# Modulated block with S5 scan, Hyena convolution and gated feed-forward network

A Trainium2 kernel in raw Bass, and a series of changes to it. Each change is traced through the code, then its result is given.

Each engine runs its own program inside one `nc.Block`, and semaphores order every hand-over between the programs; the Pool engine first presets many of them, so that the first use of a buffer finds it free. SP, Pool and Activation queues move weights, tables and intermediates by DMA, while the PE accumulates products in the eight banks `ps[0]` to `ps[7]`, with weights split into a high and a low part. The filter network, the normalisation sums and the modulation rows are computed first, then the input products, the S5 scan with its readout, the Hyena spectrum, the merge and the feed-forward part. In the S5 readout `replicas` prepares `BB` and `XR`, `taps` fills a PSUM bank, `toeplitz` copies it to `TL`, and `chunk_outputs` multiplies with the states, pair by pair over `NPAIR` = 32 pairs. SBUF tensors are placed at fixed offsets, many of them on bytes that earlier tensors used.

## The inputs

The reference program's inputs, by name, type and shape:

~~~text
x: float32 [1, 512, 2048]
c: float32 [1, 2048]
ctx: float32 [1, 256, 2048]
c_ctx: float32 [2048]
w_ada: float32 [1, 2048, 12288]
b_ada: float32 [1, 12288]
norm_mix: float32 [1, 2048]
w_in: float32 [1, 2048, 8192]
s5_a_re: float32 [1, 2, 64, 64]
s5_a_im: float32 [1, 2, 64, 64]
s5_log_dt: float32 [1, 2, 64]
s5_b_re: float32 [1, 2, 64, 64, 16]
s5_b_im: float32 [1, 2, 64, 64, 16]
s5_c_re: float32 [1, 2, 64, 16, 64]
s5_c_im: float32 [1, 2, 64, 16, 64]
s5_d: float32 [1, 1024]
w_glu: float32 [1, 1024, 4096]
hy_conv_w: float32 [1, 3, 3072]
hy_conv_b: float32 [1, 3072]
hy_f1_w: float32 [1, 33, 64]
hy_f1_b: float32 [1, 64]
hy_f1_freq: float32 [1, 64]
hy_f2_w: float32 [1, 64, 64]
hy_f2_b: float32 [1, 64]
hy_f2_freq: float32 [1, 64]
hy_f3_w: float32 [1, 64, 2048]
hy_decay: float32 [1, 2, 1024]
hy_bias: float32 [1, 1024]
w_hy_out: float32 [1, 1024, 2048]
w_out: float32 [1, 2048, 2048]
norm_ffn: float32 [1, 2048]
w_ffn_in: float32 [1, 2048, 11264]
w_ffn_out: float32 [1, 5632, 2048]
norm_f: float32 [2048]
~~~

## The kernel

This version passes the check below. Parts that the changes do not touch are left out, as marked.

~~~python
import math
from contextlib import contextmanager
import numpy as np
import concourse.bass as bass
from concourse import mybir
P = 128
D = 2048
SEQ = 512
CTX = 256
GRID = 64
S5W = 1024
HYW = 1024
STATE = 64
GROUP = 16
HID = 64
BANDS = 16
POSD = 1 + 2 * BANDS
DFF = 5632
EPS = 1e-6
KT = D // P
ST = S5W // P
NPAIR = S5W // 32
NDQ = 2 * NPAIR
CH = 8
NC_CTX = CTX // CH
NC_LAT = SEQ // CH
NCH = NC_CTX + NC_LAT
UNIT = KT * P
QTILES = DFF // P // 4
UNIT2 = QTILES * P
N_ADA = 96
N_ADA0 = 32
U_IN = 0
U_TAB = 64
U_MRG = 68
U_OUT = 100
U_FFN = 116
U_QUARTER = 2 * QTILES + KT
V_NM, V_NF, V_NO, V_C, V_CC, V_BADA = 0, 16, 32, 48, 64, 80
# ... lines 40 to 42 left out
ALU = mybir.AluOpType
ACT = mybir.ActivationFunctionType
MUL, ADD, SUB = ALU.mult, ALU.add, ALU.subtract
MAGIC = 12582912.0
# ... lines 47 to 49 left out
PI_SAFE = 3.1415925
class Chain:
    def __init__(self, eng, sem):
        self.eng, self.sem, self.base, self.k = eng, sem, 0, 0
    def mark(self, ins):
        ins.then_inc(self.sem, 1)
        self.k += 1
    def wait(self):
        self.eng.wait_ge(self.sem, self.base + self.k)
    def link(self, ins):
        self.mark(ins)
        self.wait()
    @contextmanager
    def loop(self, lo, hi, marks):
        start = self.base + self.k
        with self.eng.Fori(lo, hi) as i:
            self.base, self.k = start + (i - lo) * marks, 0
            yield i
            assert self.k == marks, (self.k, marks)
        self.base, self.k = start + (hi - lo) * marks, 0
def block_kernel(nc, vecs_d, w_as_d, w_am_d, w_ar_d, w_in_d, w_glu_d, w_hy_d, w_out_d, w_fi_d, w_fo_d, x_d, ctx_d,
# ... lines 71 to 74 left out
    def at(name, off_kb, shape, dt=F32):
        return nc.alloc_sbuf_tensor_at(name, shape, dt, offset=base + int(off_kb * kb))
# ... lines 77 to 108 left out
    T = [at(f"tmp{j}", 16 + 2 * j, [P, 512]) for j in range(16)]
# ... lines 110 to 112 left out
    hc_hi = at("hc_hi", 126, [P, KT, CTX], F32R)
    hc_lo = at("hc_lo", 142, [P, KT, CTX], F32R)
    gst = [at(f"gate_st{j}", 158 + 2 * j, [P, SEQ]) for j in range(2)]
    zx1 = at("zx1", 162, [P, SEQ])
    ada1 = [at(f"ada1_{j}", 166 + 4 * j, [P, 1024]) for j in range(2)]
    acc1 = at("acc1", 174, [P, 1024])
    u_ch = at("u_ch", 182, [P, ST, CTX + SEQ])
    uh = at("uh", 126, [P, ST, SEQ])
    x0z = at("x0z", 142, [P, ST, SEQ])
    X = at("states", 62, [P, NCH, 2, NDQ])
    s5b = at("s5b", 110, [P, NDQ, 2, GROUP])
    s5c = at("s5c", 118, [P, NDQ, 2, GROUP])
    U4 = at("u4", 158, [P, NPAIR, (CTX + SEQ) // 4])
    bbar = at("bbar", 182, [P, NDQ, 2, 32])
    BL = [at(f"b_lam{d}", 16 + 2 * d, [P, 2, CH, 32]) for d in range(2)]
    MT = [at(f"m_in{d}", 20 + 2 * d, [P, 4, P]) for d in range(2)]
    prod = [at(f"prod{j}", 24 + 1.25 * j, [P, 2, CH + 1, GROUP]) for j in range(4)]
    CL = [[at(f"c_lam{j}{d}", (30, 16, 198, 110)[j] + 2.5 * d, [P, 2, CH + 1, 32]) for d in range(2)] for j in range(4)]
    BB = [[at(f"b_rep{par}{d}", 35 + 2 * par + d, [P, 2, 4, 32]) for d in range(2)] for par in range(2)]
    TL = [at(f"toeplitz{par}", 39 + 2 * par, [P, 2, CH, 32]) for par in range(2)]
    rec = at("rec", 44, [P, 2, 2, NDQ])
    XR = [at(f"states_back{j}", 43 + 0.5 * j, [P, 2, NC_LAT]) for j in range(2)]
    bt = [at(f"bt{j}", 24 + 2 * j, [P, NPAIR, GROUP]) for j in range(4)]
    y_ch = at("y_ch", 94, [P, ST, SEQ])
    yg_hi = at("yg_hi", 62, [P, ST, SEQ], F32R)
    yg_lo = at("yg_lo", 78, [P, ST, SEQ], F32R)
    uT_hi = at("uT_hi", 94, [P, 4, 512], F32R)
    uT_lo = at("uT_lo", 102, [P, 4, 512], F32R)
    tf_hi = at("tf_hi", 158, [P, 2, 4, 512], F32R)
    tf_lo = at("tf_lo", 174, [P, 2, 4, 512], F32R)
    tg_hi = at("tg_hi", 110, [P, 2, 4, 512], F32R)
# ... lines 144 to 162 left out
    ps = [nc.alloc_psum_tensor(f"ps{j}", [P, 512], F32) for j in range(8)]
# ... lines 164 to 166 left out
    s5a = at("s5a", 32, [P, 3, NDQ])
    feats = at("feats", 36, [POSD, SEQ])
    f1w = at("f1w", 38, [POSD, HID])
    f2w = at("f2w", 38.5, [HID, HID])
    fpar = at("fpar", 39, [HID, 4])
    pwt = at("pow_b_tmp", 39.5, [P, 2, CH, NPAIR])
    pw = at("pow_tmp", 42, [P, 2, CH + 1, NDQ])
    def sem(name):
        return nc.alloc_semaphore(name)
    s_vec, s_par, s_filt, s_tabf, s_x, s_ctx = (sem(n) for n in
        ("vec_loaded", "s5a_loaded", "filter_loaded", "tabf_loaded", "x_loaded", "ctx_loaded"))
    s_pos = sem("postab_loaded")
    as_in = [sem(f"ada_shift_loaded{j}") for j in range(4)]
    am_in = [sem(f"ada_scale_loaded{j}") for j in range(2)]
    as_used, am_used, ada1_used = sem("ada_shift_used"), sem("ada_scale_used"), sem("ada1_used")
    as_red, am_row, am_ps = sem("shift_reduced"), sem("scale_rows_ready"), sem("scale_psum")
    s_rs, c_mod, cv_, ch_, cl_ = (sem(n) for n in
        ("ctx_rstd_ready", "mod_coef_ready", "hc_ready", "hc_hi_ready", "hc_lo_ready"))
    ada1_in = [sem(f"ada1_loaded{j}") for j in range(2)]
    w_in = [sem(f"w_loaded{j}") for j in range(2)]
    w_hi, w_lo, w_used = sem("w_hi_ready"), sem("w_lo_ready"), sem("w_used")
    dch, ach, pch = sem("dve_chain"), sem("act_chain"), sem("pool_chain")
    s_silu = sem("silu_c_ready")
    acc1_red = sem("ada1_acc_reduced")
    s_h1p, s_h1a, s_h1 = sem("filter_psum"), sem("filter_arg"), sem("filter_sin")
    f3_ps, f3_free, s_win, s_tap = sem("f3_psum"), sem("f3_free"), sem("window_ready"), sem("taps_ready")
    s_absd = sem("decay_abs")
    kf_ps, kf_free = sem("kf_psum"), sem("kf_evac")
# ... lines 195 to 205 left out
    u4a, u4d = sem("u4_act"), sem("u4_dve")
    bl_rd = [sem(f"blam_ready{d}") for d in range(2)]
    cl_rd = [sem(f"clam_ready{d}") for d in range(2)]
    bl_tr, mt_rd, xs_ps, xs_ev = (sem(n) for n in ("blam_transposed", "m_in_ready", "x_psum", "x_stored"))
    rec_dn = sem("scan_done")
    s_bneg, s_zero = sem("s5b_conjugated"), sem("s5_tables_cleared")
    bb_rd, l_ps, tl_a, tl_d, y_ps, y_ev = (sem(n) for n in
        ("brep_ready", "taps_psum", "toepl_act", "toepl_dve", "y_psum", "y_stored"))
    ych, ycd, gel, ygh, ygl = (sem(n) for n in ("ych_act", "ych_dve", "gelu_ready", "yg_hi_ready", "yg_lo_ready"))
    tab_h, tab_l = sem("tab_hi_ready"), sem("tab_lo_ready")
    ut_ps, ut_h, ut_l = sem("uT_psum"), sem("uT_hi_ready"), sem("uT_lo_ready")
    pq_ps, pq_ev, k_in = sem("spec_psum"), sem("spec_free"), [sem(f"kf_in{j}") for j in range(2)]
    yv, yh, yl = sem("Y_ready"), sem("Y_hi_ready"), sem("Y_lo_ready")
    cv_ps, cv_free, ov, oh, ol = (sem(n) for n in ("conv_psum", "conv_free", "hyo_ready", "hyo_hi_ready", "hyo_lo_ready"))
    gt_in = [sem(f"gates_loaded{j}") for j in range(2)]
    m_sg, m_free, m_sum, m_hi, m_lo = (sem(n) for n in
        ("glu_sigmoid", "merge_free", "merged_ready", "merged_hi_ready", "merged_lo_ready"))
    xa_in = [sem(f"xacc_loaded{j}") for j in range(4)]
    o_free = sem("out_free")
# ... lines 225 to 229 left out
    o_rd, s_out = sem("out_ready"), sem("out_stored")
    def halves(tensor, ri, idx0, idx1):
        return [tensor[64 * g:64 * g + 64, ri, idx0:idx1, 16 * g:16 * g + 16] for g in range(2)]
    gates_v = gates_d.rearrange("(g m) p t -> g m p t", g=2)
    with nc.Block() as block:
        @block.sync
        def _(sp):
            sp.dma_start(vecs[:, :], vecs_d).then_inc(s_vec, 16)
            sp.dma_start(ident[:, :], ident_d).then_inc(s_vec, 16)
            sp.dma_start(s5a[:, :, :], s5a_d).then_inc(s_par, 16)
            sp.dma_start(feats[:, :], feats_d).then_inc(s_filt, 16)
            sp.dma_start(f1w[:, :], f1w_d).then_inc(s_filt, 16)
            sp.dma_start(f2w[:, :], f2w_d).then_inc(s_filt, 16)
            sp.dma_start(fpar[:, :], fpar_d).then_inc(s_filt, 16)
            sp.dma_start(f3w[0:HID, :], f3w_d).then_inc(s_filt, 16)
            sp.dma_start(decay[:, :], decay_d.to_broadcast([P, 2 * HYW])).then_inc(s_filt, 16)
            for s in range(2):
                sp.dma_start(tab_f[:, s, :, :], tabs_d[s].rearrange("p (t k) -> p t k", t=4)).then_inc(s_tabf, 16)
# ... lines 248 to 297 left out
            for g in range(4):
                sp.wait_ge(o_rd, 4 * (g + 1))
                sp.dma_start(out_d[4 * g:4 * g + 4].rearrange("k p t -> p k t"),
                             xacc[:, 4 * g:4 * g + 4, :]).then_inc(s_out, 16)
            sp.wait_ge(s_out, 64)
        @block.gpsimd
        def _(pool):
            for s, n in ((as_used, 4), (am_used, 2), (w_used, 2), (u_fa, 2), (u_fd, 2), (hy_free, 2), (g_free, 2), (m_free, 2), (o_free, 2),
                         (fa_free, 1), (fd_free, 2), (s_squ, 2), (f3_free, 1),
                         (ada1_used, 1), (bl_tr, 2), (mt_rd, 2), (xs_ps, 2), (xs_ev, 2), (l_ps, 2), (y_ps, 4), (tl_a, 2),
                         (tl_d, 2), (y_ev, 2), (ft_rd, 1), (g_st[0], 16), (g_st[1], 16)):
                pool.sem_inc(s, n)
            chain = Chain(pool, pch)
            link = chain.link
            tt, ts = pool.tensor_tensor, pool.tensor_scalar
            pool.memset(ones[:, :], 1.0).then_inc(s_cmod, 1)
            for g in range(4):
                pool.dma_start(x_raw[:, 4 * g:4 * g + 4, :], x_d[:, 4 * g:4 * g + 4, :]).then_inc(s_x, 16)
            pool.dma_start(postab[:, :, :], postab_d).then_inc(s_pos, 16)
            pool.dma_start(c_raw[:, :, :], ctx_d).then_inc(s_ctx, 16)
            for g in range(4):
                pool.wait_ge(s_xp, 4 * g + 4)
                pool.dma_start(xp_d[:, 4 * g:4 * g + 4, :], x_raw[:, 4 * g:4 * g + 4, :]).then_inc(s_xpo, 16)
            pool.wait_ge(s_rs, 1)
            for k in range(KT):
                ins = tt(c_raw[:, k, :], c_raw[:, k, :], rs_c[:, :], MUL)
            link(ins)
            for st in range(8):
                f, cs = st // 2, st % 2
                pool.wait_ge(kf_free, st + 1)
                for half in range(2):
                    pool.dma_start(kf_d[f, cs, :, 512 * half:512 * half + 512],
                                   T[12 + 2 * (st % 2) + half][:, :]).then_inc(kf_out[st % 2], 16)
            pool.wait_ge(c_mod, 1)
            for i in range(KT // 2):
                for b in range(2):
                    k = 2 * i + b
                    ts(T[10 + b][:, 0:CTX], c_raw[:, k, :], mul_c[:, k:k + 1], mod_c[:, k:k + 1],
                       MUL, ADD).then_inc(cv_, 1)
                for b in range(2):
                    k = 2 * i + b
                    pool.wait_ge(ch_, k + 1)
                    tt(hc_lo[:, k, :], T[10 + b][:, 0:CTX], hc_hi[:, k, :].bitcast(F32), SUB).then_inc(cl_, 1)
                pool.wait_ge(cl_, 2 * i + 2)
            for e in range(2):
                pool.dma_start(ada1[e][:, :], w_ar_d[e]).then_inc(ada1_in[e], 16)
            with pool.Fori(1, 64) as g:
                for e in range(2):
                    pool.wait_ge(ada1_used, 2 * g + e)
                    pool.dma_start(ada1[e][:, :], w_ar_d[2 * g + e]).then_inc(ada1_in[e], 16)
            pool.wait_ge(w_used, 2 + U_TAB)
            pool.dma_start(s5b[:, :, :, :], s5b_d).then_inc(s_bc, 16)
            pool.dma_start(s5c[:, :, :, :], s5c_d).then_inc(s_bc, 16)
            pool.wait_ge(s_bc, 32)
            link(ts(s5b[:, :, 1, :], s5b[:, :, 1, :], -1.0, None, MUL))
            pool.sem_inc(s_bneg, 1)
            pool.wait_ge(s_zero, 1)
# ... lines 355 to 392 left out
        def _(act):
            chain = Chain(act, ach)
            def split_hi(n, half, b, cols=UNIT):
                act.wait_ge(w_in[b], 16 * (half + 1))
                act.wait_ge(w_used, n + 1)
                act.activation(hi[b][:, 0:cols], raw[b][:, 0:cols], ACT.Copy).then_inc(w_hi, 1)
# ... lines 399 to 408 left out
            act.wait_ge(s_h1a, 1)
            act.activation(fh[2][:, :], fh[0][:, :], ACT.Sin).then_inc(s_h1, 1)
            act.wait_ge(s_h1a, 2)
            act.activation(fh[3][:, :], fh[0][:, :], ACT.Sin).then_inc(s_h1, 1)
            act.wait_ge(s_absd, 1)
            for t in range(4):
                if t:
                    act.wait_ge(s_tap, t)
                for c in range(4):
                    act.activation(T[4 + c][:, :], decay[:, 512 * c:512 * c + 512], ACT.Exp,
                                   scale=vecs[:, V_NEGT + t:V_NEGT + t + 1]).then_inc(s_win, 1)
            for k in range(2 * KT):
# ... lines 421 to 424 left out
                else:
                    if k == KT:
                        act.wait_ge(s_ctx, 16)
                    act.activation(sqr[k % 2][:, 0:CTX], c_raw[:, k - KT, :], ACT.Square).then_inc(s_sq, 1)
            for v, w in enumerate((SEQ, CTX)):
                act.wait_ge(s_var, v + 1)
                act.activation(T[2][:, 0:w], T[1][:, 0:w], ACT.Sqrt).then_inc(s_sqrt, 1)
            act.wait_ge(s_tap, 4)
            act.wait_ge(am_used, 2 + KT)
            for j in range(4):
# ... lines 435 to 445 left out
            with act.Fori(0, KT // 2) as i:
                for b in range(2):
                    act.wait_ge(s_hv, 2 * i + b + 1)
                    act.activation(h_hi[:, 2 * i + b, :], T[8 + b][:, :], ACT.Copy).then_inc(s_hh, 1)
                    act.wait_ge(cv_, 2 * i + b + 1)
                    act.activation(hc_hi[:, 2 * i + b, :], T[10 + b][:, 0:CTX], ACT.Copy).then_inc(ch_, 1)
            act.wait_ge(s_hl, KT)
            act.wait_ge(cl_, KT)
            for j in range(2):
                act.wait_ge(kf_out[j], 128)
            with act.Fori(0, 4) as i:
                for b in range(2):
                    split_hi(2 * i + b + 1, i + b, 1 - b)
                    act.wait_ge(w_used, 2 + 2 * i + b + 1)
                    act.activation(u_ch[:, 2 * i + b, CTX:CTX + SEQ], ps[b][:, :], ACT.Copy).then_inc(u_fa, 1)
            with act.Fori(0, 12) as i:
                for b in range(2):
                    split_hi(8 + 2 * i + b + 1, 4 + i + b, 1 - b)
            def gate_tile(i, b):
                act.wait_ge(w_used, 2 + 32 + 2 * i + b + 1)
                act.wait_ge(g_st[b], 16 * i + 16)
                act.activation(gst[b][:, :], ps[b][:, :], ACT.Sigmoid).then_inc(g_free, 1)
                act.wait_ge(g_free, 2 + 2 * i + b + 1)
                act.dma_start(gates_d[2 * i + b], gst[b][:, :]).then_inc(g_st[b], 16)
# ... lines 470 to 485 left out
            with act.Fori(0, NPAIR) as q:
                for d in range(2):
                    act.wait_ge(bl_tr, 2 * q + d + 3)
                    act.wait_ge(xs_ps, 2 * q + d + 1)
                    act.activation(MT[d][:, :, :].rearrange("p a b -> p (a b)"), ps[d][:, :],
                                   ACT.Copy).then_inc(mt_rd, 1)
                for d in range(2):
                    act.wait_ge(xs_ps, 2 * q + d + 3)
                    src = ps[2 + d][:, 0:2 * NCH].rearrange("p (r c) -> p c r", r=2)
                    dq = NPAIR * d + q
                    if d == 0:
                        act.activation(X[:, :, :, dq], src, ACT.Copy).then_inc(xs_ev, 1)
                    else:
                        act.activation(X[:, 0:NC_CTX, :, dq], src[:, NC_CTX - 1::-1, :], ACT.Copy)
                        act.activation(X[:, NC_CTX:NCH, :, dq], src[:, NCH - 1:NC_CTX - 1:-1, :],
                                       ACT.Copy).then_inc(xs_ev, 1)
            act.wait_ge(rec_dn, 1)
            def replicas(q, par):
                act.wait_ge(l_ps, q + 1)
                act.wait_ge(y_ps, q + 3)
                act.activation(XR[par][:, :, ::-1], X[:, NC_CTX - 1:NCH - 1, :, NPAIR + q].rearrange("p c r -> p r c"),
                               ACT.Copy)
                for d in range(2):
                    ins = act.activation(BB[par][d][:, :, :, :],
                                         bbar[:, NPAIR * d + q, :, :].unsqueeze(2).to_broadcast([P, 2, 4, 32]),
                                         ACT.Copy)
                ins.then_inc(bb_rd, 1)
            def toeplitz(q, par):
                act.wait_ge(l_ps, q + 3)
                for j in range(3):
                    for a in range(2):
                        o7 = 32 * (CH - 1 - 4 * a - j)
                        ins = act.activation(TL[par][32 * j:32 * j + 32, a, :, :].rearrange("p i h -> p (i h)"),
                                             ps[4 + 2 * par][32 * j:32 * j + 32, o7:o7 + 256], ACT.Copy)
                ins.then_inc(tl_a, 1)
            replicas(0, 0)
            with act.Fori(0, NPAIR // 2 - 1) as i:
                for par in range(2):
                    replicas(2 * i + par + 1, 1 - par)
                    toeplitz(2 * i + par, par)
            replicas(NPAIR - 1, 1)
            toeplitz(NPAIR - 2, 0)
            toeplitz(NPAIR - 1, 1)
            act.wait_ge(y_ev, NPAIR + 2)
            for q in range(4):
                for j in range(0, 4, 2):
                    ins = act.activation(y_ch[32 * q:32 * q + 32, :, j::4],
                                         U4[32 * j:32 * j + 32, q::4, CTX // 4:], ACT.Copy)
            ins.then_inc(ych, 1)
            act.wait_ge(ych, 1)
            act.wait_ge(ycd, 1)
            for g in range(2):
# ... lines 538 to 545 left out
            def transposed_u(half):
                for t in range(4):
                    act.wait_ge(ut_ps, 4 * half + t + 1)
                    act.activation(uT_hi[:, t, :], ps[t % 2][:, :], ACT.Copy).then_inc(ut_h, 1)
            def spectrum(half):
                for f in range(4):
                    for c in range(2):
                        act.wait_ge(yv, 8 * half + 2 * f + c + 1)
                        if half and f == 0 and c == 0:
                            act.wait_ge(cv_ps, 4)
                        act.activation(Y_hi[:, c, f, :], ct[2 + c][:, :], ACT.Copy).then_inc(yh, 1)
            def conv_out(half):
                for c in range(4):
                    i = 4 * half + c
                    act.wait_ge(ov, i + 1)
                    act.activation(hyo_hi[:, i, :], ct[1][:, :], ACT.Copy).then_inc(oh, 1)
# ... lines 562 to 568 left out
            conv_out(1)
            def merge(n, m, half, mm, last=False):
                split_hi(n + 1, half, 1, 1024)
                act.wait_ge(w_used, n + 3)
                act.activation(S0[mm][:, :], ps[3 * mm + 1][:, :], ACT.Sigmoid).then_inc(m_sg, 1)
                split_hi(n + 2, half + 1, 0)
                act.wait_ge(m_sum, m + 1)
                act.activation(mg_hi[:, m, :], S1[mm][:, :], ACT.Copy).then_inc(m_hi, 1)
# ... lines 577 to 583 left out
            def sqrt_and_h(v):
                act.wait_ge(s_var, v + 1)
                act.activation(ct[3][:, :], ct[2][:, :], ACT.Sqrt).then_inc(s_sqrt, 1)
# ... lines 587 to 593 left out
                def pair(i, cols):
                    n, half = n0 + 2 * i, n0 // 2 + i
                    split_hi(n + 1, half, 1)
                    act.wait_ge(w_used, n + 3)
                    act.activation(f_s[:, :], ps[0][:, :], ACT.Silu).then_inc(fa_free, 1)
                    split_hi(n + 2, half + 1, 0, cols)
                    act.wait_ge(ft_rd, g0 + i + 2)
                    act.activation(a_hi[:, i, :], f_t[:, :], ACT.Copy).then_inc(fh_rd, 1)
# ... lines 602 to 613 left out
        def _(dve):
# ... lines 615 to 617 left out
            def split_lo(n, b, cols=UNIT):
                dve.wait_ge(w_hi, n + 1)
                tt(lo[b][:, 0:cols], raw[b][:, 0:cols], hi[b][:, 0:cols].bitcast(F32), SUB).then_inc(w_lo, 1)
            def reduce_angle(dst, k, src, shift):
                link(ts(k, src, 1.0 / (2 * math.pi), shift / (2 * math.pi), MUL, ADD))
                link(ts(k, k, MAGIC, MAGIC, ADD, SUB))
                link(stt(dst, k, -TWO_PI_1, src, MUL, ADD))
                link(stt(dst, k, -TWO_PI_2, dst, MUL, ADD))
                link(stt(dst, k, -TWO_PI_3, dst, MUL, ADD))
                link(ts(dst, dst, shift, PI_SAFE, ADD, ALU.min))
                return ts(dst, dst, -PI_SAFE, None, ALU.max)
            def rstd(v, sums, a, b, c, out, w):
                dve.wait_ge(s_ss, v + 1)
                link(ts(a, sums, 1.0 / D, EPS, MUL, ADD))
                dve.reciprocal(b, a).then_inc(s_var, 1)
                dve.wait_ge(s_sqrt, v + 1)
                link(tt(b, c, c, MUL))
                link(tt(b, b, a, MUL))
                link(ts(b, b, -0.5, 1.5, MUL, ADD))
                link(tt(out, b, c, MUL))
            a_re, a_im = s5a[:, 0, :], s5a[:, 1, :]
            L = [lt[:, j, :] for j in range(13)]
# ... lines 640 to 687 left out
            for ri in range(2):
                dve.tensor_copy(lam8[:, 0, ri, :], pw[:, 0, CH, :])
                ts(lam8[:, 1, ri, :], pw[:, 1, CH, :], (-1.0, 1.0)[ri], None, MUL)
            dve.wait_ge(s_filt, 96)
            for layer in range(2):
                dve.wait_ge(s_h1p, layer + 1)
                link(ts(fh[1][:, :], ps[0][0:HID, :], fpar[:, 2 * layer:2 * layer + 1],
                        fpar[:, 2 * layer + 1:2 * layer + 2], ADD, MUL))
                k = T[4][0:HID, :]
                reduce_angle(fh[0][:, :], k, fh[1][:, :], 0.0).then_inc(s_h1a, 1)
            link(ts(T[5][:, :], decay[:, 0:512], -1.0, None, MUL))
            for c in range(4):
# ... lines 700 to 713 left out
            for t in range(4):
# ... lines 715 to 724 left out
                for half in range(2):
                    tt(taps_s[:, t, 512 * half:512 * half + 512], T[4 + half][:, :], T[6 + half][:, :], ADD)
                    ins = tt(taps_d[:, t, 512 * half:512 * half + 512], T[4 + half][:, :], T[6 + half][:, :], SUB)
                ins.then_inc(s_tap, 1)
            def shift_rows(half, i):
                for j in range(4):
                    n = KT * half + 4 * i + j
                    dve.wait_ge(as_in[j], 16 * (4 * half + i + 1))
                    dve.wait_ge(as_used, 4 + n)
                    for v in range(2):
                        ins = stt(acc_s[half][:, v, :], ada_s[j][:, :], silu_c[:, bass.ds(4 * i + j, 1), v],
                                  acc_s[half][:, v, :], MUL, ADD)
                    ins.then_inc(as_used, 1)
            dve.wait_ge(s_tap, 4)
            for a in acc_s:
                ins = dve.memset(a[:, :, :], 0.0)
            link(ins)
            dve.wait_ge(s_silu, 1)
            shift_rows(0, 0)
            shift_rows(0, 1)
            rstd(0, ps[2][:, :], T[0][:, :], T[1][:, :], T[2][:, :], T[3][:, :], SEQ)
            rstd(1, ps[3][:, 0:CTX], T[0][:, 0:CTX], T[1][:, 0:CTX], T[2][:, 0:CTX], rs_c[:, :], CTX)
            dve.sem_inc(s_rs, 1)
            with dve.Fori(2, 4) as i:
# ... lines 749 to 780 left out
            def modulated(src, rs, tmp, mul, mod, shift0, done, dst_hi, dst_lo):
                with dve.Fori(0, KT // 2) as i:
                    for b in range(2):
                        k = 2 * i + b
                        stt(tmp[b], src[:, k, :], mul[:, bass.ds(k, 1)], rs, MUL, MUL).then_inc(s_hm, 1)
                    for b in range(2):
                        k = 2 * i + b
                        dve.wait_ge(s_hm, k + 1)
                        ts(tmp[b], tmp[b], mod[:, bass.ds(shift0 + k, 1)], None, ADD).then_inc(s_hv, 1)
                    for b in range(2):
                        k = 2 * i + b
# ... lines 792 to 794 left out
            def ada_rows(g, k0):
                for e in range(2):
                    dve.wait_ge(ada1_used, 16 * g + k0 + e + 1)
                    dve.wait_ge(ada1_in[e], 16 * (8 * g + 1) + 8 * k0)
                    stt(acc1[:, :], ada1[e][:, :], silu_c[:, bass.ds(k0 + e, 1), 0], acc1[:, :], MUL, ADD
                        ).then_inc(ada1_used, 1)
            link(dve.memset(acc1[:, :], 0.0))
            with dve.Fori(0, 4) as i:
                for b in range(2):
                    split_lo(2 * i + b + 1, 1 - b)
                    ada_rows(0, 4 * i + 2 * b)
                    dve.wait_ge(w_used, 2 + 2 * i + b + 1)
                    dve.tensor_copy(u_ch[:, 2 * i + b, 0:CTX], ps[2 + b][:, 0:CTX]).then_inc(u_fd, 1)
            for part in range(3):
                dve.wait_ge(acc1_red, part + 1)
# ... lines 810 to 827 left out
            def gate_units(g, last):
                dve.wait_ge(acc1_red, g + 4)
                link(dve.memset(acc1[:, :], 0.0))
                for j in range(8):
                    if not (last and j == 7):
                        split_lo(32 + 8 * g + j + 1, 1 - j % 2)
                    ada_rows(4 + g, 2 * j)
# ... lines 835 to 882 left out
            with chain.loop(0, NPAIR, 1) as q:
                table(q, BL[0], pow_b[:, :, :, q].unsqueeze(3).to_broadcast([P, 2, CH, GROUP]),
                      s5b[:, q, :, :].unsqueeze(2).to_broadcast([P, 2, CH, GROUP]), CH, prod[0], prod[1],
                      (bl_tr, 2 * q + 1), bl_rd[0])
            dve.wait_ge(xs_ev, NDQ + 2)
            SCAN = 5
            with chain.loop(0, (NCH - 1) // SCAN, 3 * SCAN) as r:
# ... lines 890 to 896 left out
                for d in range(2):
                    ins = dve.memset(CL[j][d][:, :, :, :], 0.0)
            ins.then_inc(rec_dn, 1)
            dve.wait_ge(rec_dn, 1)
            def readout_matrix(q, j):
                table(q, CL[j][0], pow_c[:, :, :, q].unsqueeze(3).to_broadcast([P, 2, CH + 1, GROUP]),
                      s5c[:, q, :, :].unsqueeze(2).to_broadcast([P, 2, CH + 1, GROUP]), CH + 1, prod[0], prod[1],
                      (y_ps, q + 1), cl_rd[0])
            def toeplitz(q, par):
                dve.wait_ge(l_ps, q + 3)
                for a in range(2):
                    o7 = 32 * (CH - 1 - 4 * a - 3)
                    ins = dve.tensor_copy(TL[par][96:128, a, :, :].rearrange("p i h -> p (i h)"),
                                          ps[4 + 2 * par][96:128, o7:o7 + 256])
                ins.then_inc(tl_d, 1)
            def outputs(q, par):
                dve.wait_ge(y_ps, q + 5)
                yq = U4[:, q, CTX // 4:].rearrange("p (c a) -> p c a", a=2)
                src = ps[5 + 2 * par][:, 0:2 * NC_LAT].rearrange("p (a c) -> p c a", a=2)
                stt(yq, yq, vecs[:, bass.ds(V_D4 + q, 1)], src, MUL, ADD).then_inc(y_ev, 1)
            for q in range(3):
                readout_matrix(q, q)
            toeplitz(0, 0)
            def step(q, j, tables):
                if tables:
                    readout_matrix(q + 3, (j + 3) % 4)
                toeplitz(q + 1, (j + 1) % 2)
                outputs(q, j % 2)
# ... lines 925 to 944 left out
            def transposed_u(half):
                for t in range(4):
                    dve.wait_ge(ut_h, 4 * half + t + 1)
                    tt(uT_lo[:, t, :], ps[t % 2][:, :], uT_hi[:, t, :].bitcast(F32), SUB).then_inc(ut_l, 1)
            def spectrum(half):
                for f in range(4):
# ... lines 951 to 955 left out
                    A, B = (kfr[f % 2][:, s, :] for s in range(2))
# ... lines 957 to 969 left out
            def conv_out(half):
                for c in range(4):
                    i = 4 * half + c
                    dve.wait_ge(cv_ps, i + 1)
                    stt(ct[0][:, :], uh[:, i, :], vecs[:, V_HB + i:V_HB + i + 1], ps[6 + i % 2][:, :],
                        MUL, ADD).then_inc(cv_free, 1)
                    dve.wait_ge(cv_free, i + 1)
                    tt(ct[1][:, :], ct[0][:, :], x0z[:, i, :], MUL).then_inc(ov, 1)
                    dve.wait_ge(oh, i + 1)
                    tt(hyo_lo[:, i, :], ct[1][:, :], hyo_hi[:, i, :].bitcast(F32), SUB).then_inc(ol, 1)
# ... lines 980 to 1005 left out
            def add_square(m):
                link(tt(ct[1][:, :], xacc[:, m, :], xacc[:, m, :], MUL))
                link(tt(ct[0][:, :], ct[0][:, :], ct[1][:, :], ADD))
# ... lines 1009 to 1038 left out
                def down(m, b, cols):
                    if cols:
                        split_lo(n1 + m + 1, 1 - b, cols)
                    dve.wait_ge(w_used, 2 + n1 + m + 1)
                    ins = stt(xacc[:, m, :], ps[2 + b][:, :], mod_x[:, bass.ds(5 * KT + m, 1)], xacc[:, m, :], MUL, ADD)
                    link(ins)
                    dve.sem_inc(fd_free, 1)
                    if q == 3:
                        add_square(m)
# ... lines 1048 to 1057 left out
        def _(pe):
            mm = pe.matmul
            def product(out, wh, wl, xh, xl, nk, first=True, last=True):
                for k in range(nk):
                    mm(out, wh(k), xh(k), start=first and k == 0, stop=False)
                    mm(out, wh(k), xl(k), start=False, stop=False)
                    ins = mm(out, wl(k), xh(k), start=False, stop=last and k == nk - 1)
                return ins
            def w_tile(t, k0=0):
                return lambda k: t[:, (k0 + k) * P:(k0 + k + 1) * P]
            def x_tile(t):
                return lambda k: t[:, k, :]
            pe.wait_ge(s_cmod, 1)
            pe.wait_ge(s_silu, 1)
            def scale_row(k):
                pe.wait_ge(am_in[k % 2], 16 * (k // 2 + 1))
                for j in range(4):
                    ins = mm(ps[4 + j][0:2, :], silu_c[:, k, :], ada_m[k % 2][:, 512 * j:512 * j + 512],
                             start=k == 0, stop=k == KT - 1)
                ins.then_inc(am_used, 1)
            for k in range(4):
                scale_row(k)
            pe.wait_ge(s_filt, 96)
            mm(ps[0][0:HID, :], f1w[:, :], feats[:, :], start=True, stop=True).then_inc(s_h1p, 1)
            for k in range(4, 6):
                scale_row(k)
            pe.wait_ge(s_h1, 1)
            mm(ps[0][0:HID, :], f2w[:, :], fh[2][:, :], start=True, stop=True).then_inc(s_h1p, 1)
            pe.wait_ge(s_h1, 2)
            for t in range(4):
                pe.wait_ge(f3_free, t + 1)
                for c in range(4):
                    ins = mm(ps[c][:, :], fh[3][:, P * t:P * t + P], f3w[0:HID, 512 * c:512 * c + 512],
                             start=True, stop=True)
                ins.then_inc(f3_ps, 1)
                scale_row(6 + t)
            pe.wait_ge(f3_free, 5)
            for k in range(2 * KT):
                pe.wait_ge(s_sq, k + 1)
                dst, w = (ps[2], SEQ) if k < KT else (ps[3], CTX)
                ins = mm(dst[:, 0:w], ones[:, :], sqr[k % 2][:, 0:w], start=k % KT == 0, stop=k % KT == KT - 1)
                ins.then_inc(s_squ, 1)
                if k % 4 == 3 and k // 4 < 6:
                    scale_row(10 + k // 4)
                if k % KT == KT - 1:
                    pe.wait_ge(s_squ, 2 + k + 1)
                    pe.sem_inc(s_ss, 1)
            def spectrum_of_filter(st):
                f, cs = st // 2, st % 2
                if st >= 2:
                    pe.wait_ge(kf_free, st - 1)
                for half in range(2):
                    for t in range(4):
                        ins = mm(ps[2 * (st % 2) + half][:, :], tab_f[:, cs, t, P * f:P * f + P],
                                 (taps_s, taps_d)[cs][:, t, 512 * half:512 * half + 512], start=t == 0, stop=t == 3)
                ins.then_inc(kf_ps, 1)
            def reduce_shift(half):
                pe.wait_ge(as_used, 4 + KT * (half + 1))
                for j in range(8):
                    for v in range(2):
                        ins = mm(ps[5][:, 2 * (8 * half + j) + v:2 * (8 * half + j) + v + 1],
                                 acc_s[half][:, v, P * j:P * j + P], ones[:, 0:1], start=True, stop=True)
                ins.then_inc(as_red, 1)
            pe.wait_ge(s_tabf, 32)
            pe.wait_ge(s_tap, 4)
            spectrum_of_filter(0)
            pe.wait_ge(s_sqrt, 2)
            spectrum_of_filter(1)
            pe.wait_ge(am_row, 1)
            for j in range(KT):
                ins = mm(ps[4][:, 2 * j:2 * j + 2], row_m[0:2, P * j:P * j + P], ident[0:2, 0:2], start=True, stop=True)
            ins.then_inc(am_ps, 1)
            for st in range(2, 8):
                spectrum_of_filter(st)
                if st == 5:
                    reduce_shift(0)
            reduce_shift(1)
            def ada_columns(g):
                pe.wait_ge(ada1_used, 16 * (g + 1) + 1)
                for j in range(8):
                    ins = mm(ps[7][:, bass.ds(8 * g + j, 1)], acc1[:, P * j:P * j + P], ones[:, 0:1],
                             start=True, stop=True)
                ins.then_inc(acc1_red, 1)
            pe.wait_ge(kf_free, 8)
# ... lines 1142 to 1161 left out
            def unit(n, b, free):
                pe.wait_ge(w_lo, n + 1)
                pe.wait_ge(*free)
                ins = product(ps[b][:, :], w_tile(hi[b]), w_tile(lo[b]), x_tile(h_hi), x_tile(h_lo), KT)
                ins.then_inc(w_used, 1)
# ... lines 1167 to 1181 left out
            with pe.Fori(0, NPAIR) as q:
                for d in range(2):
                    pe.wait_ge(bl_rd[d], q + 1)
                    pe.wait_ge(mt_rd, 2 * q + d + 1)
                    for ri in range(2):
                        for a in range(2):
                            ins = pe.transpose(ps[d][:, (2 * ri + a) * P:(2 * ri + a + 1) * P],
                                               BL[d][:, ri, 4 * a:4 * a + 4, :].rearrange("p j h -> p (j h)"),
                                               ident[:, :])
                    ins.then_inc(bl_tr, 1)
                for d in range(2):
                    pe.wait_ge(mt_rd, 2 * q + d + 3)
                    pe.wait_ge(xs_ev, 2 * q + d + 1)
                    for ri in range(2):
                        for a in range(2):
                            ins = mm(ps[2 + d][:, NCH * ri:NCH * ri + NCH], MT[d][:, 2 * ri + a, :],
                                     U4[:, q, a::2], start=a == 0, stop=a == 1)
                    ins.then_inc(xs_ps, 1)
            pe.wait_ge(rec_dn, 1)
            def taps(q, j):
                for d in range(2):
                    pe.wait_ge(cl_rd[d], q + 1)
                pe.wait_ge(bb_rd, q + 1)
                pe.wait_ge(tl_a, q + 1)
                pe.wait_ge(tl_d, q + 1)
                par = j % 2
                jobs = [(1, 0, 256, 1), (0, 224, 256, 0), (0, 256, 480, 1)]
                for n, (d, c0, c1, i0) in enumerate(jobs):
                    for ri in range(2):
                        rhs = CL[j][d][:, ri, i0:i0 + (c1 - c0) // 32, :].rearrange("p m h -> p (m h)")
                        ins = mm(ps[4 + 2 * par][:, c0:c1], BB[par][d][:, ri, :, :].rearrange("p a b -> p (a b)"),
                                 rhs, start=n == 0 and ri == 0, stop=ri == 1 and n == 2, skip_group_check=True)
                ins.then_inc(l_ps, 1)
            def chunk_outputs(q, j):
                par, C = j % 2, CL[j]
                pe.wait_ge(tl_a, q + 3)
                pe.wait_ge(tl_d, q + 3)
                pe.wait_ge(y_ev, q + 1)
                for a in range(2):
                    out = ps[5 + 2 * par][:, NC_LAT * a:NC_LAT * a + NC_LAT]
                    for ri in range(2):
                        mm(out, C[0][:, ri, 4 * a + 1:4 * a + 5, :].rearrange("p m h -> p (m h)"),
                           X[:, NC_CTX - 1:NCH - 1, ri, q], start=ri == 0, stop=False)
                        mm(out, C[1][:, ri, 4 * a:4 * a + 4, :].rearrange("p m h -> p (m h)"),
                           XR[par][:, ri, :], start=False, stop=False)
                    for ai in range(2):
                        ins = mm(out, TL[par][:, ai, 4 * a:4 * a + 4, :].rearrange("p m h -> p (m h)"),
                                 U4[:, q, CTX // 4 + ai::2], start=False, stop=ai == 1)
                ins.then_inc(y_ps, 1)
            taps(0, 0)
            with pe.Fori(0, NPAIR // 4 - 1) as i:
                for j in range(4):
                    taps(4 * i + j + 1, (j + 1) % 4)
                    chunk_outputs(4 * i + j, j)
# ... lines 1236 to 1240 left out
            def transpose_u(half):
                for t in range(4):
                    n = 4 * half + t
                    if n >= 2:
                        pe.wait_ge(ut_l, n - 1)
                    for c in range(4):
                        ins = pe.transpose(ps[t % 2][:, P * c:P * c + P], uh[:, 4 * half + c, P * t:P * t + P], ident[:, :])
                    ins.then_inc(ut_ps, 1)
            def spectrum(half):
                for f in range(4):
                    n = 4 * half + f
                    if n >= 2:
                        pe.wait_ge(pq_ev, n - 1)
                    for s in range(2):
                        ins = product(ps[2 + 2 * (f % 2) + s][:, :], lambda t: tf_hi[:, s, t, P * f:P * f + P],
                                      lambda t: tf_lo[:, s, t, P * f:P * f + P], x_tile(uT_hi), x_tile(uT_lo), 4)
                    ins.then_inc(pq_ps, 1)
# ... lines 1258 to 1301 left out
            pe.wait_ge(s_acc, 1)
            mm(ps[4][:, :], ones[:, :], ct[0][:, :], start=True, stop=True).then_inc(s_ss, 1)
            def first_unit():
                pe.wait_ge(w_lo, U_FFN + 1)
# ... lines 1306 to 1313 left out
            def second_unit():
                pe.wait_ge(w_lo, U_FFN + 2)
                pe.wait_ge(ft_rd, 1)
                ins = product(ps[1][:, :], w_tile(hi[1]), w_tile(lo[1]), x_tile(h2_hi), x_tile(h2_lo), KT)
                ins.then_inc(w_used, 1)
# ... lines 1319 to 1338 left out
            pe.wait_ge(s_acc, 2)
            mm(ps[4][:, :], ones[:, :], ct[0][:, :], start=True, stop=True).then_inc(s_ss, 1)
def tables():
    f32 = np.float32
# ... lines 1343 to 1358 left out
    def tiled(m):
        return m.reshape(4, P, SEQ).transpose(1, 0, 2).reshape(P, 4 * SEQ)
    tabs = np.stack([tiled(cos.T), tiled(sin.T), tiled(cos / SEQ), tiled(sin / SEQ)]).astype(f32)
    return postab, np.ascontiguousarray(feats.T), negt, tabs, np.eye(P, dtype=f32)
def kernel(**inputs):
# ... lines 1364 to 1368 left out
    def units(w):
        r, c = w.shape
        return cont(w.reshape(r // P, P, c // P, P).transpose(2, 1, 0, 3).reshape(c // P, P, r))
    def by_channel(v):
        return v.reshape(-1, P).T
# ... lines 1374 to 1384 left out
    d4 = np.tile(a["s5_d"][0].reshape(NPAIR, 32).T, (4, 1))
# ... lines 1386 to 1389 left out
    def poles(v):
        return v.reshape(2, NPAIR, 2, STATE).transpose(2, 3, 0, 1).reshape(P, NDQ)
    log_dt = np.broadcast_to(a["s5_log_dt"][0][:, :, None], (2, 2 * NPAIR, STATE))
    s5a = cont(np.stack([poles(a["s5_a_re"][0]), poles(a["s5_a_im"][0]), poles(log_dt)], axis=1))
    def modes(re, im, perm):
        v = np.stack([re, im]).transpose(perm)
        v = v.reshape(2, 2, NPAIR, 2, STATE, GROUP).transpose(3, 4, 1, 2, 0, 5)
        return cont(v.reshape(P, NDQ, 2, GROUP))
# ... lines 1398 to 1415 left out
    for name, v in data.items():
        arrays[f"in_{name}"] = v
        args.append(nc.dram_tensor(f"in_{name}", v.shape, F32, kind="ExternalInput").ap())
    args.append(nc.dram_tensor("out", (KT, P, SEQ), F32, kind="ExternalOutput").ap())
    args.append(nc.dram_tensor("xp", (P, KT, SEQ), F32, kind="Internal").ap())
    args.append(nc.dram_tensor("gates", (2 * KT, P, SEQ), F32, kind="Internal").ap())
    args.append(nc.dram_tensor("kf", (4, 2, P, HYW), F32, kind="Internal").ap())
# ... lines 1423 to 1426 left out
~~~

## The check

Each version is built for the chip and then run in the instruction-level simulator with its race detector on. The run must end, and the outputs must be finite and agree with the reference within bounds. A version can fail by a data race (a PSUM bank conflict among them), a semaphore race, a deadlock, NaN or inf, wrong values, a read of memory that it has not written, or a refusal by the build. The simulator fills memory that was never written with NaN and refuses most reads of bytes that still belong to an earlier tile.

## Change 1, to the kernel above

~~~diff
--- before.py
+++ after.py
@@ -1067,6 +1067,11 @@
                 return lambda k: t[:, (k0 + k) * P:(k0 + k + 1) * P]
             def x_tile(t):
                 return lambda k: t[:, k, :]
+            pe.wait_ge(s_filt, 96)
+            mm(ps[0][0:HID, :], f1w[:, :], feats[:, :], start=True, stop=True).then_inc(s_h1p, 1)
+            pe.wait_ge(s_h1, 1)
+            mm(ps[0][0:HID, :], f2w[:, :], fh[2][:, :], start=True, stop=True).then_inc(s_h1p, 1)
+            pe.wait_ge(s_h1, 2)
             pe.wait_ge(s_cmod, 1)
             pe.wait_ge(s_silu, 1)
             def scale_row(k):
~~~

The change issues both filter-layer matmuls at the head of the PE program, before the `s_cmod` and `s_silu` waits, and leaves the later pair in place. Two things are to be checked: whether the early waits on `s_h1` can be met without any `scale_row` having run, and whether the second pair finds `ps[0]` free and its extra counts on `s_h1p` release no wait early.

The six loads that raise `s_filt` to 96 are plain `sp.dma_start` lines near the head of SP's program. The first product counts `s_h1p` to 1. The Vector engine waits for `layer + 1`, reads `ps[0][0:HID]` and counts `s_h1a`, and the Activation engine's Sin writes `fh[2]` and counts `s_h1`. The second layer takes the same path to 2. `scale_row` writes `ps[4 + j]` and counts `am_used`; the chain uses neither, and `act.wait_ge(am_used, 2 + KT)` stands behind both Sins. Both early waits are met with no row done.

Past `pe.wait_ge(s_h1, 2)` the second Sin has run. It waited for the second `s_h1a`, which comes, through `link`, after the Vector read of `ps[0]`. The later pair thus writes a bank whose reads have ended, and its own `s_h1` waits are already met. It raises `s_h1p` to 3 and 4 after the waits for 1 and 2 have passed. Its operands `feats`, `f1w` and `f2w` lie on bytes of `T[10]` and `T[11]`, which the printed lines first write in the Pool engine's context loop, behind `pool.wait_ge(kf_free, st + 1)`. The third-layer matmuls then overwrite `ps[0]` with `start=True`, and the Trainium skill's TensorE page states that matmuls complete in program order.

Verdict: it passes the check.

Result: the version passed the check.

## Change 2, to the kernel above

~~~diff
--- before.py
+++ after.py
@@ -1090,7 +1090,7 @@
                     ins = mm(ps[c][:, :], fh[3][:, P * t:P * t + P], f3w[0:HID, 512 * c:512 * c + 512],
                              start=True, stop=True)
                 ins.then_inc(f3_ps, 1)
-                scale_row(6 + t)
+                scale_row(t)
             pe.wait_ge(f3_free, 5)
             for k in range(2 * KT):
                 pe.wait_ge(s_sq, k + 1)
~~~

The change makes the four `scale_row` calls inside the filter's third-layer loop take rows `t` instead of rows `6 + t`. Two things are to be checked: whether each of the `KT` rows is accumulated into `ps[4 + j]` exactly once, with `start` only on the first, and whether `ada_m[k % 2]` holds row `k` whenever the `am_in` wait lets `scale_row(k)` read it.

The PE now takes rows 0 to 5, then 0 to 3, then 10 to 15. Rows 6 to 9 are never accumulated, and the second `scale_row(0)` carries `start=k == 0`, which discards the sums of rows 0 to 5 in `ps[4 + j]`. That is a fault of value.

`scale_row(k)` waits for `16 * (k // 2 + 1)` on `am_in[k % 2]`, so rows 0, 2, 4 and 6 are the first four fills of `ada_m[0]`, complete at 16, 32, 48 and 64. In the kernel above `scale_row(6)` is the seventh call and waits for 64, so the load of row 6 needs no more than the `am_used` counts of six calls. Those six calls are unchanged here.

The seventh call is now `scale_row(0)`. Its wait for 16 was met long before, and the highest count that the PE has awaited on `am_in[0]` is 48, from `scale_row(4)`. The fourth DMA into `ada_m[0]` is released, and no PE wait up to this call covers its completion at 64. The matmul reads the buffer unordered against that write, which is a data race.

Verdict: it fails with a data race.

Result: the version failed with a data race.

~~~text
RaceCondition: Single-core race (core 0)
READ(ada_scale0_78) without proper synchronization with prior op WRITE(ada_scale0_78) that updates ada_scale_loaded0 to 64, but this READ only waited on ada_scale_loaded0 >= 48. The prior op is SDMA packets on HWDGE queue of SP (qSPDynamicHW) engines 0,1,2,3,4,5,6,7,8,9,10,11,12,13,14,15 (#17 on engine 0).
Prior Instruction I-226 :  SP DMACopy out=[dt.float32@ada_scale0_78_set:[[2048, 128], [1, 2048]], R64[SP_bcreg0_lo:SP_bcreg0_hi]] in=[dt.float32@in_w_am_set:R[SP_tmp_224][[2048, 128], [1, 2048]], R64[SP_bcreg0_lo:SP_bcreg0_hi]] queue=qSPDynamicHW mode=Copy oob_is_err=True cce_op=AluOpType.bypass single_packet=False ant_dge_precooked=True  update:S[ada_scale_loaded0]+=16
[cut]
~~~

## Change 3, to the kernel above

~~~diff
--- before.py
+++ after.py
@@ -128,10 +128,10 @@
     MT = [at(f"m_in{d}", 20 + 2 * d, [P, 4, P]) for d in range(2)]
     prod = [at(f"prod{j}", 24 + 1.25 * j, [P, 2, CH + 1, GROUP]) for j in range(4)]
     CL = [[at(f"c_lam{j}{d}", (30, 16, 198, 110)[j] + 2.5 * d, [P, 2, CH + 1, 32]) for d in range(2)] for j in range(4)]
-    BB = [[at(f"b_rep{par}{d}", 35 + 2 * par + d, [P, 2, 4, 32]) for d in range(2)] for par in range(2)]
+    BB = [[at(f"b_rep{j}{d}", (35, 37, 115, 46)[j] + d, [P, 2, 4, 32]) for d in range(2)] for j in range(4)]
     TL = [at(f"toeplitz{par}", 39 + 2 * par, [P, 2, CH, 32]) for par in range(2)]
     rec = at("rec", 44, [P, 2, 2, NDQ])
-    XR = [at(f"states_back{j}", 43 + 0.5 * j, [P, 2, NC_LAT]) for j in range(2)]
+    XR = [at(f"states_back{j}", (43, 43.5, 45, 45.5)[j], [P, 2, NC_LAT]) for j in range(4)]
     bt = [at(f"bt{j}", 24 + 2 * j, [P, NPAIR, GROUP]) for j in range(4)]
     y_ch = at("y_ch", 94, [P, ST, SEQ])
     yg_hi = at("yg_hi", 62, [P, ST, SEQ], F32R)
@@ -304,7 +304,7 @@
         def _(pool):
             for s, n in ((as_used, 4), (am_used, 2), (w_used, 2), (u_fa, 2), (u_fd, 2), (hy_free, 2), (g_free, 2), (m_free, 2), (o_free, 2),
                          (fa_free, 1), (fd_free, 2), (s_squ, 2), (f3_free, 1),
-                         (ada1_used, 1), (bl_tr, 2), (mt_rd, 2), (xs_ps, 2), (xs_ev, 2), (l_ps, 2), (y_ps, 4), (tl_a, 2),
+                         (ada1_used, 1), (bl_tr, 2), (mt_rd, 2), (xs_ps, 2), (xs_ev, 2), (l_ps, 4), (y_ps, 4), (tl_a, 2),
                          (tl_d, 2), (y_ev, 2), (ft_rd, 1), (g_st[0], 16), (g_st[1], 16)):
                 pool.sem_inc(s, n)
             chain = Chain(pool, pch)
@@ -500,32 +500,36 @@
                         act.activation(X[:, NC_CTX:NCH, :, dq], src[:, NCH - 1:NC_CTX - 1:-1, :],
                                        ACT.Copy).then_inc(xs_ev, 1)
             act.wait_ge(rec_dn, 1)
-            def replicas(q, par):
+            def replicas(q, j):
                 act.wait_ge(l_ps, q + 1)
-                act.wait_ge(y_ps, q + 3)
-                act.activation(XR[par][:, :, ::-1], X[:, NC_CTX - 1:NCH - 1, :, NPAIR + q].rearrange("p c r -> p r c"),
+                act.wait_ge(y_ps, q + 1)
+                act.activation(XR[j][:, :, ::-1], X[:, NC_CTX - 1:NCH - 1, :, NPAIR + q].rearrange("p c r -> p r c"),
                                ACT.Copy)
                 for d in range(2):
-                    ins = act.activation(BB[par][d][:, :, :, :],
+                    ins = act.activation(BB[j][d][:, :, :, :],
                                          bbar[:, NPAIR * d + q, :, :].unsqueeze(2).to_broadcast([P, 2, 4, 32]),
                                          ACT.Copy)
                 ins.then_inc(bb_rd, 1)
             def toeplitz(q, par):
-                act.wait_ge(l_ps, q + 3)
+                act.wait_ge(l_ps, q + 5)
                 for j in range(3):
                     for a in range(2):
                         o7 = 32 * (CH - 1 - 4 * a - j)
                         ins = act.activation(TL[par][32 * j:32 * j + 32, a, :, :].rearrange("p i h -> p (i h)"),
                                              ps[4 + 2 * par][32 * j:32 * j + 32, o7:o7 + 256], ACT.Copy)
                 ins.then_inc(tl_a, 1)
-            replicas(0, 0)
-            with act.Fori(0, NPAIR // 2 - 1) as i:
-                for par in range(2):
-                    replicas(2 * i + par + 1, 1 - par)
-                    toeplitz(2 * i + par, par)
-            replicas(NPAIR - 1, 1)
-            toeplitz(NPAIR - 2, 0)
-            toeplitz(NPAIR - 1, 1)
+            for q in range(3):
+                replicas(q, q)
+            with act.Fori(0, NPAIR // 4 - 1) as i:
+                for j in range(4):
+                    q = 4 * i + j
+                    toeplitz(q, j % 2)
+                    replicas(q + 3, (j + 3) % 4)
+            for j in range(4):
+                q = NPAIR - 4 + j
+                toeplitz(q, j % 2)
+                if j == 0:
+                    replicas(q + 3, 3)
             act.wait_ge(y_ev, NPAIR + 2)
             for q in range(4):
                 for j in range(0, 4, 2):
@@ -903,7 +907,7 @@
                       s5c[:, q, :, :].unsqueeze(2).to_broadcast([P, 2, CH + 1, GROUP]), CH + 1, prod[0], prod[1],
                       (y_ps, q + 1), cl_rd[0])
             def toeplitz(q, par):
-                dve.wait_ge(l_ps, q + 3)
+                dve.wait_ge(l_ps, q + 5)
                 for a in range(2):
                     o7 = 32 * (CH - 1 - 4 * a - 3)
                     ins = dve.tensor_copy(TL[par][96:128, a, :, :].rearrange("p i h -> p (i h)"),
@@ -1209,7 +1213,7 @@
                 for n, (d, c0, c1, i0) in enumerate(jobs):
                     for ri in range(2):
                         rhs = CL[j][d][:, ri, i0:i0 + (c1 - c0) // 32, :].rearrange("p m h -> p (m h)")
-                        ins = mm(ps[4 + 2 * par][:, c0:c1], BB[par][d][:, ri, :, :].rearrange("p a b -> p (a b)"),
+                        ins = mm(ps[4 + 2 * par][:, c0:c1], BB[j][d][:, ri, :, :].rearrange("p a b -> p (a b)"),
                                  rhs, start=n == 0 and ri == 0, stop=ri == 1 and n == 2, skip_group_check=True)
                 ins.then_inc(l_ps, 1)
             def chunk_outputs(q, j):
@@ -1223,7 +1227,7 @@
                         mm(out, C[0][:, ri, 4 * a + 1:4 * a + 5, :].rearrange("p m h -> p (m h)"),
                            X[:, NC_CTX - 1:NCH - 1, ri, q], start=ri == 0, stop=False)
                         mm(out, C[1][:, ri, 4 * a:4 * a + 4, :].rearrange("p m h -> p (m h)"),
-                           XR[par][:, ri, :], start=False, stop=False)
+                           XR[j][:, ri, :], start=False, stop=False)
                     for ai in range(2):
                         ins = mm(out, TL[par][:, ai, 4 * a:4 * a + 4, :].rearrange("p m h -> p (m h)"),
                                  U4[:, q, CTX // 4 + ai::2], start=False, stop=ai == 1)
~~~

The change gives `BB` and `XR` four copies each, lets `replicas` run up to three pairs ahead of `toeplitz`, and indexes the copies by `j` on the PE. Two things are to be checked: whether the new addresses of `BB` and `XR` overlap nothing live, and whether each `toeplitz` write of `TL[par]` follows the `chunk_outputs` that last read it, including in the unrolled tail.

A `BB` copy takes 2 KB per partition, 1 KB for each `d`, and an `XR` copy 0.5 KB. `BB[0]` and `BB[1]` fill 35 to 39, `TL` 39 to 43, `XR` 43 to 44 and 45 to 46 around `rec`, and `BB[3]` 46 to 48, the bytes of `T[15]`, whose DMAs end before `act.wait_ge(kf_out[j], 128)` passes. `BB[2]` at 115 to 117 lies above `CL[3]`, which ends at 114.75, and inside `s5b`. The tables made from `s5b` are consumed before `xs_ev` reaches `NDQ + 2`, `rec_dn` follows that, and `replicas` follows `rec_dn`. `replicas(q, j)` waits for `taps(q - 4)` and `chunk_outputs(q - 4)`, the last readers of copy `j`.

`TL[par]` is read by `chunk_outputs(q - 2)` before `toeplitz(q)` rewrites it. With preset 4, `l_ps` at `q + 5` stands for `taps(q)`. The removed `act.wait_ge(y_ps, q + 3)` held `replicas(q)`, and through `bb_rd` `taps(q)`, for `chunk_outputs(q - 2)`. The kernel above ends, so the unchanged PE order has `chunk_outputs(q - 2)` ahead of `taps(q)` for every pair, tail included. Matmuls complete in program order, by the Trainium skill's TensorE page.

Verdict: it passes the check.

Result: the version passed the check.
